# A change to a kernel

A Trainium2 kernel in raw Bass. Each change is traced through the code before it is run; then its result is given, and at the end why.

## The inputs

From the reference program:

~~~python
D_MODEL = 1024
BATCH = 1
SEQ = 1024
DEPTH = 2
GRID_W = 64
CTX_LEN = 256
HEAD_DIM = 64
N_FREQ = HEAD_DIM // 4
RET_HEADS = 4
SWA_Q_HEADS = 8
SWA_KV_HEADS = 2
GDN_HEADS = 4
RET_W = RET_HEADS * HEAD_DIM
SWA_W = SWA_Q_HEADS * HEAD_DIM
SWA_KV_W = SWA_KV_HEADS * HEAD_DIM
GDN_W = GDN_HEADS * HEAD_DIM
MIX_W = RET_W + SWA_W + GDN_W
IN_W = 4 * RET_W + SWA_W + 2 * SWA_KV_W + 4 * GDN_W + 4 * GDN_HEADS
WINDOW = 128
Q_BLOCK = 128
RET_CHUNK = 64
GDN_CHUNK = 64
CONV_W = 3
D_FF = ((8 * D_MODEL + 3 * 256 - 1) // (3 * 256)) * 256
ROPE_BASE = 10000.0
EPS = 1e-6
NEG_INF = -1e30
N_MOD = 6
kernel_name = 'hybrid_parallel_heads_dit_block'
_drawn_inputs = setup_inputs
def setup_inputs(seed: int = 0) -> dict:
    key = jax.random.key(seed)
    ks = jax.random.split(key, 20)
    def nrm(k, shape, scale):
        return jax.random.normal(k, shape, jnp.float32) * scale
    dt = jnp.exp(jax.random.uniform(ks[15], (DEPTH, 2, GDN_HEADS), jnp.float32,
                                    minval=np.log(1e-3), maxval=np.log(1e-1)))
    return {
        'x': nrm(ks[0], (BATCH, SEQ, D_MODEL), 1.0),
        'c': nrm(ks[1], (BATCH, D_MODEL), 1.0),
        'ctx': nrm(ks[2], (BATCH, CTX_LEN, D_MODEL), 1.0),
        'c_ctx': nrm(ks[3], (D_MODEL,), 1.0),
        'ada_w': nrm(ks[4], (DEPTH, D_MODEL, N_MOD * D_MODEL), 0.5 * D_MODEL ** -0.5),
        'ada_b': nrm(ks[5], (DEPTH, N_MOD * D_MODEL), 0.02),
        'norm_mix_w': 1.0 + nrm(ks[6], (DEPTH, D_MODEL), 0.02),
        'norm_ffn_w': 1.0 + nrm(ks[7], (DEPTH, D_MODEL), 0.02),
        'w_in': nrm(ks[8], (DEPTH, D_MODEL, IN_W), D_MODEL ** -0.5),
        'ret_rate': 5.0 + jnp.arange(RET_HEADS, dtype=jnp.float32) + nrm(ks[9], (DEPTH, 2, RET_HEADS), 0.1),
        'ret_norm_w': 1.0 + nrm(ks[10], (DEPTH, RET_W), 0.02),
        'swa_sinks': nrm(ks[11], (DEPTH, SWA_Q_HEADS), 1.0),
        'gdn_conv_w': nrm(ks[12], (DEPTH, CONV_W, 3 * GDN_W), CONV_W ** -0.5),
        'gdn_a_log': jnp.log(jax.random.uniform(ks[13], (DEPTH, 2, GDN_HEADS), jnp.float32,
                                                minval=1.0, maxval=16.0)),
        'gdn_dt_bias': dt + jnp.log(-jnp.expm1(-dt)),
        'gdn_norm_w': 1.0 + nrm(ks[14], (DEPTH, HEAD_DIM), 0.02),
        'w_out': nrm(ks[16], (DEPTH, MIX_W, D_MODEL), MIX_W ** -0.5),
        'w_ffn_in': nrm(ks[17], (DEPTH, D_MODEL, 2 * D_FF), D_MODEL ** -0.5),
        'w_ffn_out': nrm(ks[18], (DEPTH, D_FF, D_MODEL), D_FF ** -0.5),
        'final_norm_w': 1.0 + nrm(ks[19], (D_MODEL,), 0.02),
    }
def setup_inputs(seed=0):
    import zlib
    import numpy as np
    out = dict(_drawn_inputs(seed))
    spreads = {}
    factors = {'norm_mix_w': 7.427,
     'norm_ffn_w': 6.519,
     'ret_norm_w': 8.0,
     'swa_sinks': 8.0,
     'gdn_norm_w': 8.0,
     'final_norm_w': 2.833}
    for name, (base, spread) in spreads.items():
        noise = np.random.default_rng([zlib.crc32(name.encode()), seed]).standard_normal(out[name].shape)
        drawn = base * np.exp(spread * noise) if base else spread * noise
        out[name] = __import__('jax').numpy.asarray(drawn.astype(out[name].dtype))
    for name, factor in factors.items():
        out[name] = (out[name] * factor).astype(out[name].dtype)
    return out
~~~

## The kernel

This version passes the check below. Parts that the changes do not touch are left out, as marked.

~~~python
from contextlib import ExitStack
import numpy as np
import concourse.bass as bass
from concourse import mybir
ALU = mybir.AluOpType
ACT = mybir.ActivationFunctionType
AX = mybir.AxisListType
F32 = mybir.dt.float32
F32R = mybir.dt.float32r
P = 128
DM = 1024
KC = DM // P
# ... lines 13 to 17 left out
RH, SH, GH = 4, 8, 4
# ... lines 19 to 47 left out
    def sem(self, name):
        s = self.mem.enter_context(self.nc.semaphore(f"{self.name}_{name}"))
        self.sems.append(s)
        return s
# ... lines 52 to 60 left out
class Modulation:
    def __init__(self, nc, st, alloc, parts, cs, ada_w, ada_b, norms, ident, mods, first=None):
# ... lines 63 to 135 left out
    def gpsimd_begin(self, pool):
        pool.tensor_copy(self.pick, self.ident[:, 0:2]).then_inc(self.picked, 1)
        for quarter in range(1, 4):
            pool.wait_ge(self.picked, quarter)
            pool.tensor_tensor(self.pick, self.pick, self.ident[:, 32 * quarter:32 * quarter + 2], ALU.add).then_inc(self.picked, 1)
    def gpsimd_end(self, pool):
# ... lines 142 to 144 left out
        for i, (layer, first, n) in enumerate(self.parts):
# ... lines 146 to 148 left out
            pool.tensor_tensor(mod[:, first * KC:(first + n) * KC, :], self.product[:, here, :],
                               self.bias[:, here].unsqueeze(2).broadcast_to([P, n * KC, 2]), ALU.add).then_inc(self.mod_done, 1)
        pool.wait_ge(self.mod_done, len(self.parts))
        for j, (i, turn) in enumerate(self.scales):
            mod, amix, affn = self.mods[self.parts[i][0]]
            out = amix if turn == 1 else affn
            pool.tensor_scalar(out[:], mod[:, turn * KC:(turn + 1) * KC, :], 1.0, None, ALU.add).then_inc(self.plus_one, 1)
# ... lines 156 to 203 left out
def normed_from(nc, st, x, total, scale, mod, shift0, lo, hi_t, lo_t, ones, eps, ident, scaled, spread, sums):
    slices = token_slices(lo)
    root = st.sb("root", [P, TILES, 2])
    summed, rooted, inverted, laid = st.sem("summed"), st.sem("rooted"), st.sem("inverted"), st.sem("laid")
    scaled_s, rounded, h_ready, spread_s = st.sem("scaled"), st.sem("rounded"), st.sem("h_ready"), st.sem("spread")
# ... lines 209 to 211 left out
    def pe_norm(pe):
        for g in range(lo // P, TILES):
            mm = pe.matmul(sums[:, 2 * g:2 * g + 2], total[:, g * P:(g + 1) * P], ones[:, 0:2], start=True, stop=True)
        mm.then_inc(summed, 1)
# ... lines 216 to 218 left out
    def act_norm(act, first=None, second=None):
        act.activation(warm[:], eps[:], ACT.Sqrt)
        act.wait_ge(summed, 1)
        act.activation(root[:, whole, :], sums[:, 2 * whole.start:2 * TILES].rearrange("p (g a) -> p g a", a=2), ACT.Sqrt, bias=eps[:]).then_inc(rooted, 1)
# ... lines 223 to 232 left out
    def dve_norm(dve, first=None, second=None):
# ... lines 234 to 242 left out
        def scale_one(i):
# ... lines 244 to 248 left out
            if i >= 2:
                dve.wait_ge(h_ready, i - 1)
# ... lines 251 to 254 left out
        for i in range(parts):
# ... lines 256 to 261 left out
            dve.scalar_tensor_tensor(lo_t[:, k, t0:t0 + n], scaled[i % 2][:, 0:n], mod[:, shift0 + k, v:v + 1],
                                     hi_t[:, k, t0:t0 + n].bitcast(F32), ALU.add, ALU.subtract).then_inc(h_ready, 1)
            if i == KC - 1 and second:
                second(dve)
    return act_norm, pe_norm, dve_norm, h_ready
class Squares:
    def __init__(self, st, x, total, scratch, slices, name="", order=range(KC), form=None):
# ... lines 269 to 280 left out
    def gather(self, dve, m, s):
# ... lines 282 to 284 left out
        if m:
            dve.wait_ge(self.squared, i + 1)
            into = self.form(self.total[:, t0:t0 + n])
            dve.tensor_tensor(into, into, self.room(j, n), ALU.add).then_inc(self.gathered, 1)
def front(nc, layer, x, x_copy, w_in, proj, mod, amix, ones, eps, conv_w, small, mats, tri, pack, feat, diag, inv, tot, total):
    with Stage(nc, f"frt{layer}") as st:
# ... lines 291 to 317 left out
        act_norm, pe_norm, dve_norm, h_ready = normed_from(nc, st, x, kept, amix, mod, 0, 0, h_hi, h_lo, ones, eps, mats[:, C_ID, :], scaled_n, [b_s, b_D, b_g], b_h)
        taken["side"] = taken["kept"] = 0
        pr, before, after = [[carve("x", [768]) for _ in range(2)] for _ in range(3)]
# ... lines 321 to 341 left out
        s = signals(st, """x_kept set_in cw_in in_gates in_main0 in_main1 in_side0 in_side1 const expa alneg xa xn xe xl sp g bm be b1 beta
            gu sums es nt kt dsum e1 mb de c0 c1 c2 ca cb cv sq ss rt rn kh qh qg gv turned_g turned_d khT qhT prod_e prod_o lt at nk ktp ftd
# ... lines 344 to 370 left out
        half = 2 * TILES
# ... lines 372 to 377 left out
        def substitute(eng, d, step):
            summed, multiplied = s[f"summed{d}"], s[f"multiplied{d}"]
# ... lines 380 to 382 left out
            if step:
                eng.wait_ge(summed, step)
# ... lines 385 to 389 left out
            eng.tensor_tensor(xt[d][:, :, cols, behind], xt[d][:, :, cols, behind], share, ALU.subtract).then_inc(summed, 1)
        with nc.Block() as block:
            @block.sync
            def _(sp):
# ... lines 394 to 446 left out
                for q in range(SLOTS):
# ... lines 448 to 455 left out
                    if q == base(0) - 3:
                        if x_copy is not None:
                            wait(s["x_kept"], 16)
                        wait(h_ready, 3 * KC)
# ... lines 460 to 475 left out
                for d in range(2):
                    wait(s[f"summed{d}"], 31)
# ... lines 478 to 486 left out
            def _(act):
# ... lines 488 to 510 left out
                def part(phase, j):
# ... lines 512 to 524 left out
                    if phase == 1:
                        got("sums"); spent("nt", "kt", "qg")
# ... lines 527 to 543 left out
                for q in range(SLOTS):
# ... lines 545 to 547 left out
                    for phase, j in phases(q):
                        part(phase, j)
# ... lines 550 to 554 left out
            def _(pool):
                def first_weights():
                    for k in range(KC):
# ... lines 558 to 560 left out
                        pool.tensor_tensor(w_lo[:, k, :], raw[:, k, :], w_hi[:, k, :].bitcast(F32), ALU.subtract).then_inc(w_split, 1)
# ... lines 562 to 568 left out
                def part(phase, j):
# ... lines 570 to 585 left out
                for q in range(SLOTS):
# ... lines 587 to 589 left out
                    for phase, j in phases(q):
                        part(phase, j)
# ... lines 592 to 601 left out
            def _(dve):
                def split_lo(g):
                    for k in range(KC):
                        dve.wait_ge(w_rounded, g * KC + k + 1)
                        dve.tensor_tensor(w_lo[:, k, :], raw[:, k, :], w_hi[:, k, :].bitcast(F32), ALU.subtract).then_inc(w_split, 1)
# ... lines 607 to 612 left out
                def gates():
                    dve.wait_ge(s["in_gates"], 32)
                    dve.wait_ge(s["set_in"], 16)
                    dve.tensor_tensor(xa[:], ab[:, :, 0:8], over_tiles(dtb), ALU.add).then_inc(s["xa"], 1)
# ... lines 617 to 622 left out
                    dve.tensor_scalar(b1[:], be[:], 1.0, None, ALU.add).then_inc(s["b1"], 1)
# ... lines 624 to 626 left out
                    dve.scalar_tensor_tensor(xl[:], xa[:], 0.0, xl[:], ALU.max, ALU.add).then_inc(s["sp"], 1)
# ... lines 628 to 632 left out
                def part(phase, j):
# ... lines 634 to 641 left out
                    if phase == 0:
# ... lines 643 to 649 left out
                        dve.tensor_tensor(pr[u], pr[u], before[u], ALU.add).then_inc(s["ca"], 1)
                        got("ca", "c2")
                        dve.tensor_tensor(pr[u], pr[u], after[u], ALU.add).then_inc(s["cb"], 1)
                    if phase == 1:
                        got("sq"); spent("rt")
                        dve.tensor_reduce(ss[:], heads(sq, 8), AX.X, ALU.add).then_inc(s["ss"], 1)
# ... lines 656 to 688 left out
                for q in range(max(SOLVE, first_of[GROUPS - 2])):
# ... lines 690 to 692 left out
                    for phase, j in phases(q):
                        part(phase, j)
# ... lines 695 to 705 left out
            def _(pe):
                def project(q):
# ... lines 708 to 712 left out
                    for k in range(KC):
                        if q == first_of[g]:
                            pe.wait_ge(w_split, g * KC + k + 1)
                        if g == 0:
                            pe.wait_ge(h_ready, at * KC + k + 1)
# ... lines 718 to 722 left out
                def part(phase, j):
# ... lines 724 to 730 left out
                    if phase == 0:
# ... lines 732 to 735 left out
                        mm.then_inc(s["sums"], 1)
# ... lines 737 to 761 left out
                for q in range(SLOTS):
                    project(q)
                    for phase, j in phases(q):
                        part(phase, j)
class WeightUnits:
# ... lines 767 to 780 left out
    def rest(self, dve, u, n):
        dve.wait_ge(self.rounded[u], n + 1)
        dve.tensor_tensor(self.lo[u][:], self.raw[u][:], self.hi[u][:].bitcast(F32), ALU.subtract).then_inc(self.ready[u], 1)
# ... lines 784 to 789 left out
class TurnedNorm:
    def __init__(self, st, x, total, scale, mod, shift0, slices, groups, hi, lo, ones, eps, ident, scaled, spread, sums, form=lambda ap: ap, off=0):
        self.form, self.off = form, off
        self.x, self.total, self.scale, self.mod, self.shift0, self.slices, self.groups = x, total, scale, mod, shift0, slices, groups
        self.hi, self.lo, self.ones, self.eps, self.ident, self.scaled, self.spread, self.sums = hi, lo, ones, eps, ident, scaled, spread, sums
        self.root, self.warm = st.sb("root", [P, TILES, 2]), st.sb("warm", [P, 1])
        self.summed, self.rooted, self.inverted, self.laid = (st.sem(n) for n in ("summed", "rooted", "inverted", "laid"))
        self.scaled_s, self.rounded, self.h_ready, self.spread_s = (st.sem(n) for n in ("scaled", "rounded", "h_ready", "spread"))
# ... lines 798 to 806 left out
    def pe_sums(self, pe, g, gathered, value):
        pe.wait_ge(gathered, value)
        for i in range(self.whole(g).start, self.whole(g).stop):
            mm = pe.matmul(self.sums[:, 2 * i:2 * i + 2], self.total[:, i * P:(i + 1) * P], self.ones[:, 0:2], start=True, stop=True)
        mm.then_inc(self.summed, 1)
# ... lines 812 to 817 left out
    def act_root(self, act, g):
        w = self.whole(g)
        act.wait_ge(self.summed, g + 1)
        act.activation(self.root[:, w, :], self.sums[:, 2 * w.start:2 * w.stop].rearrange("p (g a) -> p g a", a=2), ACT.Sqrt, bias=self.eps[:]).then_inc(self.rooted, 1)
    def act_round(self, act, i):
        s, k = divmod(i, KC)
# ... lines 824 to 837 left out
    def dve_scale(self, dve, i):
        s, k = divmod(i, KC)
# ... lines 840 to 843 left out
        if i >= 2:
            dve.wait_ge(self.h_ready, i - 1)
        dve.scalar_tensor_tensor(self.scaled(i, n), self.form(self.x[:, k, t0:t0 + n]), self.scale[:, k, v:v + 1], self.form(self.spread[s][:, 0:n]),
                                 ALU.mult, ALU.mult).then_inc(self.scaled_s, 1)
    def dve_rest(self, dve, i):
        s, k = divmod(i, KC)
# ... lines 850 to 853 left out
        dve.scalar_tensor_tensor(self.form(self.lo(k)[:, tok]), self.scaled(i, n), self.mod[:, self.shift0 + k, v:v + 1],
                                 self.form(self.hi(k)[:, tok]).bitcast(F32), ALU.add, ALU.subtract).then_inc(self.h_ready, 1)
# ... lines 856 to 861 left out
def mixed_ffn(nc, layer, lo, x, x_copy, w_out, units, mod, affn, ones, eps, ident, total, ys, yr):
# ... lines 863 to 873 left out
    with Stage(nc, f"ffn{layer}") as st:
# ... lines 875 to 882 left out
        norm = TurnedNorm(st, x, total, affn, mod, 3 * KC, slices, [early_s, late_s], lambda k: h[0][k], lambda k: h[1][k], ones, eps, ident,
                          lambda i, n: halves[i % 2][:, 0:n], bank[1], st.ps("sums", [P, 2 * TILES]))
        h_ready = norm.h_ready
# ... lines 886 to 931 left out
        def dve_add(dve, i, m, g):
# ... lines 933 to 935 left out
            for s in group[g]:
# ... lines 937 to 939 left out
                dve.scalar_tensor_tensor(x[:, m, t0:t0 + ln], bank[u][s][:, 0:ln], mod[:, 2 * KC + m, v:v + 1], x[:, m, t0:t0 + ln],
                                         ALU.mult, ALU.add).then_inc(free[u][s], 1)
# ... lines 942 to 951 left out
        def dve_split(dve, n):
            if n < 7:
                hi, lo_w = stored(n)
                dve.wait_ge(m_rounded, n + 1)
                dve.tensor_tensor(lo_w, w.raw[1 - n % 2][:], hi.bitcast(F32), ALU.subtract).then_inc(m_ready, 1)
# ... lines 957 to 1014 left out
        def pe_first(pe):
            def unit(u, s, summing=False):
# ... lines 1017 to 1020 left out
                for k in range(KC):
                    if u == 0:
                        pe.wait_ge(h_ready, s * KC + k + 1)
# ... lines 1024 to 1060 left out
        def dve_up(dve, j, c, n, b):
            w.rest(dve, 0, n + 1)
            def rest(s):
                t0, ln = slices[s]
                dve.wait_ge(a_rounded, c * NS + s + 1)
                dve.tensor_tensor(a_lo[:, j, t0:t0 + ln], prod[:, t0:t0 + ln], a_hi[:, j, t0:t0 + ln].bitcast(F32),
                                  ALU.subtract).then_inc(a_ready, 1)
# ... lines 1068 to 1093 left out
        def dve_down(dve, n, b, m0, each, last):
            behind = None
            for u in range(2):
                for e in range(each):
                    i, use = e % 2, b + u * (each // 2) + e // 2
                    m = m0 + (u * each + e)
                    for s, (t0, ln) in enumerate(slices):
# ... lines 1101 to 1103 left out
                        dve.scalar_tensor_tensor(xs, bank[i][s][:, 0:ln], mod[:, bass.ds(m + 5 * KC, 1), v], xs,
                                                 ALU.mult, ALU.add).then_inc(free[i][s], 1)
# ... lines 1106 to 1181 left out
def two(ap):
    return ap.rearrange("p (a n) -> p a n", a=2)
SLOT = {"m1": 0, "m4": 0, "m7": 1, "m6": 2, "m2": 2, "m5": 3, "m3": 3}
PRODUCTS = ("m1", "m6", "m5", "m7", "m4", "m2", "m3")
WEIGHT = {"m1": "b11", "m6": "t2", "m5": "t1", "m7": "t3", "m4": "t4", "m2": "b21", "m3": "b22"}
# ... lines 1187 to 1193 left out
POSTED = counted(["u2", "u3", "u4", "c22", "c21", "prod2", "c11", "a_lo2", "c12", "prod1", "a_lo1"])
ACTED = counted(["m1c", "m5c", "silu2", "a_hi2", "silu1", "a_hi1"])
MADE = counted(PRODUCTS)
def blocked_ffn(nc, layer, lo, x, x_copy, w_out, units, mod, affn, ones, eps, ident, total, ys, yr):
    H = 512
# ... lines 1199 to 1212 left out
    with Stage(nc, f"ffn{layer}") as st:
        sums_of = [st.sb(f"s_{n}", [P, 3, 4, H], F32R) for n in ("hi", "lo")]
# ... lines 1215 to 1218 left out
        bank = [[st.ps(f"bank{i}{s}", [P, H]) for s in range(NS)] for i in range(2)]
        b_q, b_p, b_r, b_s = [st.ps(f"b_{n}", [P, H]) for n in "qprs"]
        strip = [x[:, 2 * i:2 * i + 2, 0:lo] for i in range(4)]
        operand = {"m1": lambda i: [h[n][i][:, at[0]] for n in range(2)], "m2": lambda i: [h[n][4 + i][:, at[0]] for n in range(2)],
                      "m3": lambda i: [h[n][i][:, at[1]] for n in range(2)], "m4": lambda i: [h[n][4 + i][:, at[1]] for n in range(2)],
                      "m5": lambda i: [sums_of[n][:, 0, i] for n in range(2)], "m6": lambda i: [sums_of[n][:, 1, i] for n in range(2)],
                      "m7": lambda i: [sums_of[n][:, 2, i] for n in range(2)]}
        place = {"m1": b_q, "m2": b_q, "m6": b_p, "m7": b_p, "m5": b_r, "m3": b_r, "m4": b_s}
        m1, u2, m5, u3 = strip
        t1, t2 = tall
        unit_of = lambda w, u: w[:, 2 * u:2 * u + 2].rearrange("p s n -> p (s n)")
        norm = TurnedNorm(st, x, total, affn, mod, 3 * KC, slices, [[0], [1]], lambda k: h[0][k], lambda k: h[1][k], ones, eps, ident,
                          lambda i, n: strip[2 + i % 2], bank[1], b_s, two, lo)
        h_ready = norm.h_ready
        sq_mix = [Squares(st, x, total, strip[0:2], [slices[s]], f"part{s}_", form=two) for s in range(NS)]
        squares = [Squares(st, x, total, strip[2 * s:2 * s + 2], [slices[s]], f"end{s}_", form=two) for s in range(NS)]
        full = [[st.sem(f"full{i}{s}") for s in range(NS)] for i in range(2)]
        free = [[st.sem(f"free{i}{s}") for s in range(NS)] for i in range(2)]
        a_rounded, a_ready = st.sem("a_rounded"), st.sem("a_ready")
        x_in = [st.sem(f"x_in{m}") for m in range(KC)]
        m_landed, w_landed = [[st.sem(f"{n}_landed{u}") for u in range(2)] for n in "mw"]
# ... lines 1240 to 1246 stand in the diff
        spots = [1, 1, 1, 1, 1, 1, 2]
        def early_steps(q):
            done = sum(spots[:max(q - 1, 0)])
            return list(norm.steps(0))[done:done + (spots[q - 1] if q else 0)]
        def pe_mix(pe, s, m):
            u = m % 2
            pe.wait_ge(m_ready, m + 1)
            if m >= 2:
                pe.wait_ge(free[u][s], m // 2)
            for k in range(KC):
                f = slice(k * P, (k + 1) * P)
                mm = three_passes(pe, bank[u][s][:], kept(0, m)[:, f], kept(1, m)[:, f], mixed_in(0, k)[:, at[s]], mixed_in(1, k)[:, at[s]],
                                  k == 0, k == KC - 1)
                if s == 1 and k == 4 and m == 0:
                    norm.pe_sums(pe, 0, sq_mix[0].gathered, gathers)
                if s == 1 and k == 4 and m == 1:
                    norm.pe_spread(pe, 0, free[1], MB)
            mm.then_inc(full[u][s], 1)
        def dve_add(dve, s, m):
            u = m % 2
            t0, ln = slices[s]
            dve.wait_ge(x_in[m], 16)
            dve.wait_ge(full[u][s], m // 2 + 1)
            dve.scalar_tensor_tensor(x[:, m, t0:t0 + ln], bank[u][s][:], mod[:, 2 * KC + m, 0:1], x[:, m, t0:t0 + ln],
                                     ALU.mult, ALU.add).then_inc(free[u][s], 1)
# ... lines 1272 to 1274 left out
        def dve_split(dve, m):
            dve.wait_ge(m_rounded, m + 1)
            dve.tensor_tensor(kept(1, m), raw[m % 2][:], kept(0, m).bitcast(F32), ALU.subtract).then_inc(m_ready, 1)
# ... lines 1278 to 1282 left out
        def dve_unit(dve, u, count):
            dve.wait_ge(w_rounded, count)
            dve.tensor_tensor(unit_of(w_lo, u), raw[u][:], unit_of(w_hi, u).bitcast(F32), ALU.subtract).then_inc(weighed, 1)
# ... lines 1286 to 1326 left out
        def pe_first(pe):
            def unit(u, s):
# ... lines 1329 to 1331 left out
                for k in range(KC):
                    if u == 0:
                        pe.wait_ge(h_ready, s * KC + k + 1)
# ... lines 1335 to 1363 left out
                act.wait_ge(free[1][s], MB + j + 1)
                act.activation(a_hi[:, j, at[s]], tall[s], ACT.Copy).then_inc(a_rounded, 1)
            act_unit(act, 1, j + 1, 2 * j + 3)
        def dve_up(dve, j):
            dve_unit(dve, 0, 2 * j + 3)
            for s in range(NS):
                dve.wait_ge(full[1][s], MB + j + 1)
                dve.wait_ge(free[0][s], MB + j + 1)
                dve.tensor_tensor(tall[s], tall[s], bank[1][s][:], ALU.mult).then_inc(free[1][s], 1)
            for s in range(NS):
                dve.wait_ge(a_rounded, j * NS + s + 1)
                dve.tensor_tensor(a_lo[:, j, at[s]], tall[s], a_hi[:, j, at[s]].bitcast(F32), ALU.subtract).then_inc(a_ready, 1)
            dve_unit(dve, 1, 2 * j + 4)
        def summed(i):
            x0 = strip[0 if i % 2 == 0 else 3]
            x1, x2 = (strip[1], strip[2]) if i % 2 == 0 else (strip[2], strip[1])
            return x0, x1, x2
        def block_sum(n):
            if n < 12:
                i, kind = divmod(n, 3)
                which = (0, 2, 1)[kind]
# ... lines 1385 to 1422 stand in the diff
        def dve_sum(dve, n):
            src, dst, count = block_sum(n)
            dve.wait_ge(s_rounded, n + 1)
            dve.tensor_tensor(two(dst[1]), src, two(dst[0]).bitcast(F32), ALU.subtract).then_inc(s_split, 1)
        def source(n):
            return {"b11": raw[0][:, 0:H], "b21": raw[0][:, H:DM], "t3": raw[1][:, 0:H], "b22": raw[1][:, H:DM], "t1": t1, "t2": t2, "t4": t2}[n]
        def slot_of(n):
            return {"b11": 0, "t4": 0, "t3": 1, "t2": 2, "b21": 2, "t1": 3, "b22": 3}[n]
        def emptied(g, j, n):
            if n in ("t4", "b21", "b22"):
                return after_use(g, {"t4": "m1", "b21": "m6", "b22": "m5"}[n], j)
            if j == 0:
                return after_use(g - 1, "d", 0 if n in ("b11", "t3") else 1)
            return after_use(g, {"b11": "m4", "t2": "m2", "t1": "m3", "t3": "m7"}[n], 0)
        def act_weight(act, g, j, n):
            if n in ("b11", "b21"):
                act.wait_ge(w_landed[0], (3 * g + j) * 16 + 16)
            elif n == "b22":
                act.wait_ge(w_landed[1], (3 * g + j) * 16 + 16)
            else:
                act.wait_ge(weighed, weighed_at(g, f"add_{n}", j))
            act.wait_ge(begun, emptied(g, j, n))
            act.activation(w_hi[:, slot_of(n)], source(n), ACT.Copy).then_inc(w_rounded, 1)
        def dve_weight(dve, g, j, n):
            k = slot_of(n)
            dve.wait_ge(w_rounded, rounded_at(g, n, j))
            dve.tensor_tensor(w_lo[:, k], source(n), w_hi[:, k].bitcast(F32), ALU.subtract).then_inc(weighed, 1)
        def dve_add_weights(dve, g, j, n):
# ... lines 1451 to 1459 left out
            dve.tensor_tensor(out, a, b, ALU.subtract).then_inc(weighed, 1)
        def pe_product(pe, g, j, n, start):
# ... lines 1462 to 1467 left out
            elif n == "m3":
                pe.wait_ge(acted, acted_at(c, "m5c"))
                pe.wait_ge(s_split, 16)
            elif not start:
                pe.wait_ge(posted, posted_at(c - 1, {"m1": "c11", "m6": "u3", "m5": "c12", "m4": "c21"}[n]))
            if n in ("m6", "m5"):
                pe.wait_ge(s_split, 12)
# ... lines 1475 to 1495 left out
                                                  j == 0, j == 1, begun if pair == 0 and s == 1 and i == 0 and j == 0 else None)
                            mm.then_inc(full[i][s], 1)
        def dve_down(dve, g, beside):
            n = 0
            for u in range(2):
                for pair in range(2):
                    for s in (1, 0):
                        t0, ln = slices[s]
                        for i in range(2):
                            m = 4 * u + 2 * pair + i
                            dve.wait_ge(full[i][s], MB + 2 + g * 4 + u * 2 + pair + 1)
                            dve.scalar_tensor_tensor(x[:, m, t0:t0 + ln], bank[i][s][:], mod[:, 5 * KC + m, 0:1], x[:, m, t0:t0 + ln],
                                                     ALU.mult, ALU.add).then_inc(free[i][s], 1)
                            beside(n, m, s)
                            n += 1
        def act_body(act, g, j, start, ahead, sums=False):
            c = turn(g, j)
            act_weight(act, g, j, "t3")
            if sums:
                act.wait_ge(s_split, 12)
            act.wait_ge(made, made_at(c, "m1"))
            if not start:
                act.wait_ge(posted, posted_at(c - 1, "prod1"))
            act.activation(m1, two(b_q[:]), ACT.Copy).then_inc(acted, 1)
            if sums:
                act_sum(act, 14)
            act_weight(act, g, j, "t4")
            act_weight(act, g, j, "b21")
            if sums:
                act_sum(act, 15)
                act.wait_ge(s_split, 15)
            act.wait_ge(made, made_at(c, "m5"))
            if not start:
                act.wait_ge(posted, posted_at(c - 1, "a_lo2"))
            act.activation(m5, two(b_r[:]), ACT.Copy).then_inc(acted, 1)
            act_weight(act, g, j, "b22")
            if ahead:
                act_weight(act, g, 1, "b11")
            else:
                act_unit(act, 0, 3 * g + 2, after_use(g, "m4", 1))
            act.wait_ge(posted, posted_at(c, "c21"))
            act.activation(u3, u3, ACT.Silu).then_inc(acted, 1)
            act.wait_ge(posted, posted_at(c, "prod2"))
            act.activation(two(a_hi[:, j, at[1]]), m5, ACT.Copy).then_inc(acted, 1)
            act.wait_ge(posted, posted_at(c, "c11"))
            act.activation(m1, m1, ACT.Silu).then_inc(acted, 1)
            if ahead:
                act_weight(act, g, 1, "t2")
                act_weight(act, g, 1, "t1")
            act.wait_ge(posted, posted_at(c, "prod1"))
            act.activation(two(a_hi[:, j, at[0]]), u2, ACT.Copy).then_inc(acted, 1)
            if not ahead:
                act_unit(act, 1, 3 * g + 2, after_use(g, "m3", 1))
        def dve_body(dve, g, j, ahead, sums=False):
            c = turn(g, j)
            dve_weight(dve, g, j, "t3")
# ... lines 1552 to 1563 stand in the diff
            dve.wait_ge(posted, posted_at(c, "u2"))
            if sums:
                dve.wait_ge(s_split, 16)
            dve.tensor_tensor(u3, u2, two(b_p[:]), ALU.add).then_inc(posted, 1)
            dve.wait_ge(acted, acted_at(c, "m5c"))
            dve.tensor_tensor(u2, u2, m5, ALU.add).then_inc(posted, 1)
            dve.wait_ge(posted, posted_at(c, "u3"))
            dve.tensor_tensor(m5, u3, m5, ALU.add).then_inc(posted, 1)
            dve.wait_ge(made, made_at(c, "m4"))
            dve.tensor_tensor(u3, u3, two(b_s[:]), ALU.add).then_inc(posted, 1)
            if ahead:
                dve_weight(dve, g, 1, "b11")
                dve_add_weights(dve, g, 1, "t1")
            else:
                dve_unit(dve, 0, rounded_at(g, "d", 0))
            dve.wait_ge(acted, acted_at(c, "silu2"))
            dve.wait_ge(posted, posted_at(c, "c22"))
            dve.tensor_tensor(m5, u3, m5, ALU.mult).then_inc(posted, 1)
            if ahead:
                dve_add_weights(dve, g, 1, "t2")
                dve_add_weights(dve, g, 1, "t3")
            dve.wait_ge(made, made_at(c, "m2"))
            dve.tensor_tensor(m1, m1, two(b_q[:]), ALU.add).then_inc(posted, 1)
            dve.wait_ge(acted, acted_at(c, "a_hi2"))
            dve.tensor_tensor(two(a_lo[:, j, at[1]]), m5, two(a_hi[:, j, at[1]]).bitcast(F32), ALU.subtract).then_inc(posted, 1)
# ... lines 1589 to 1592 left out
            dve.tensor_tensor(u2, u2, two(b_r[:]), ALU.add).then_inc(posted, 1)
            dve.wait_ge(acted, acted_at(c, "silu1"))
            dve.wait_ge(posted, posted_at(c, "c12"))
            dve.tensor_tensor(u2, m1, u2, ALU.mult).then_inc(posted, 1)
            if ahead:
                dve_weight(dve, g, 1, "t1")
            dve.wait_ge(acted, acted_at(c, "a_hi1"))
            dve.tensor_tensor(two(a_lo[:, j, at[0]]), u2, two(a_hi[:, j, at[0]]).bitcast(F32), ALU.subtract).then_inc(posted, 1)
            if not ahead:
                dve_unit(dve, 1, rounded_at(g, "d", 1))
        def next_weights(dve, g):
            def beside(n, m, s):
                if n == 8:
                    dve_weight(dve, g + 1, 0, "b11")
                if n in (9, 10, 11):
                    dve_add_weights(dve, g + 1, 0, f"t{n - 8}")
                if n == 15:
                    dve_weight(dve, g + 1, 0, "t2")
                    dve_weight(dve, g + 1, 0, "t1")
            return beside
        def act_ahead(act, g):
            for n in ("b11", "t2", "t1"):
                act_weight(act, g, 0, n)
# ... lines 1616 to 1625 stand in the diff
            behind = []
            def gather(m, s):
                if m >= 2:
                    dve.wait_ge(squares[s].gathered, m - 1)
                squares[s].gather(dve, m, 0)
            def beside(n, m, s):
                if behind:
                    gather(*behind.pop())
                behind.append((m, s))
            dve_down(dve, NG - 1, beside)
            gather(*behind.pop())
        def last_squares(act):
            for u in range(2):
                for pair in range(2):
                    for s in (1, 0):
                        for i in range(2):
                            act.wait_ge(free[i][s], MB + 2 + (NG - 1) * 4 + u * 2 + pair + 1)
                            squares[s].square(act, 4 * u + 2 * pair + i, 0)
        with nc.Block() as block:
            @block.sync
            def _(sp):
                for m in range(KC):
# ... lines 1648 to 1651 left out
                    sp.dma_start(raw[u][:], units[bass.ds(n * 2 + u, 1)].rearrange("a p n -> (a p) n")).then_inc(w_landed[u], 16)
                for u in range(2):
                    sp.wait_ge(m_ready, KC - 1 + u)
                    load(u, 0)
                for n in range(1, 3):
                    for u in range(2):
                        sp.wait_ge(weighed, 2 * n + u - 1)
                        load(u, n)
                with sp.Fori(1, NG) as g:
                    for u in range(2):
                        sp.wait_ge(weighed, weighed_at(g - 1, "d", u))
                        load(u, g * 3)
                    for j in range(2):
                        sp.wait_ge(weighed, weighed_at(g, "b21", j))
                        load(0, g * 3 + j + 1)
                        sp.wait_ge(weighed, weighed_at(g, "b22", j))
                        load(1, g * 3 + j + 1)
            @block.gpsimd
            def _(pool):
                for u in range(2):
                    pool.wait_ge(m_landed[u], 16)
# ... lines 1673 to 1688 stand in the diff
                act_sum(act, 13)
                act_weight(act, 1, 0, "t2")
                act_weight(act, 1, 0, "t1")
                act_body(act, 1, 0, True, True, True)
                act_body(act, 1, 1, False, False)
                with act.Fori(2, NG) as g:
                    act_ahead(act, g)
                    act_body(act, g, 0, False, True)
                    act_body(act, g, 1, False, False)
                last_squares(act)
            @block.vector
# ... lines 1700 to 1710 stand in the diff
                dve_down(dve, 1, next_weights(dve, 1))
                with dve.Fori(2, NG - 1) as g:
                    dve_body(dve, g, 0, True)
                    dve_body(dve, g, 1, False)
                    dve_down(dve, g, next_weights(dve, g))
                dve_body(dve, NG - 1, 0, True)
                dve_body(dve, NG - 1, 1, False)
                last_down(dve)
            @block.tensor
            def _(pe):
                for s, m in passes:
                    pe_mix(pe, s, m)
                pe_first(pe)
                pe_up(pe)
                pe_down(pe, 0)
                for j in range(2):
                    for n in PRODUCTS:
                        pe_product(pe, 1, j, n, j == 0)
                pe_down(pe, 1)
                with pe.Fori(2, NG) as g:
                    for j in range(2):
# ... lines 1732 to 1766 left out
def meet(nc, layer, proj, rope, small, mats, ksteps, qsteps, pack, inv, feat, tot, us, swq, swk, t0, k_raw, q_first, early):
    with Stage(nc, f"met{layer}") as st:
# ... lines 1769 to 1802 left out
        with nc.Block() as block:
# ... lines 1804 to 1923 left out
            def _(act):
# ... lines 1925 to 1932 left out
                def plain(t):
                    u, r = t % 2, t % NR
                    act.wait_ge(ins[r], (t // NR + 1) * 32)
                    if t >= 2:
                        act.wait_ge(o_pack[u], (t // 2) * 16)
                    act.activation(pk[u][:, T_RV:T_RV + 256], pr[r][:, V_R:V_R + 256], ACT.Copy).then_inc(s["rv"], 1)
# ... lines 1939 to 1949 left out
                plain(0)
# ... lines 1951 to 1957 left out
                for t in range(TILES):
# ... lines 1959 to 1962 left out
                    if t + 1 < TILES:
                        plain(t + 1)
# ... lines 1965 to 1974 left out
            def _(dve):
# ... lines 1976 to 1988 left out
                def rotate(t):
# ... lines 1990 to 1997 left out
                    if t == 0:
# ... lines 1999 to 2002 left out
                        dve.tensor_tensor(early.mask, eg[:, 0], eg[:, 1], ALU.add).then_inc(s["masked"], 1)
# ... lines 2004 to 2008 left out
                    dve.tensor_tensor(hot[:, 0:640], hot[:, 0:640], swp[u][:, 0:640], ALU.add)
                    side = lambda ap: ap[:, 640:1152].rearrange("p (u c n) -> p u c n", u=2, c=4)
                    dve.tensor_tensor(hp[:].rearrange("p (c u n) -> p u c n", c=4, u=2), side(hot), side(swp[u]), ALU.add).then_inc(s["rotated"], 1)
# ... lines 2012 to 2089 left out
        cut = lambda lo, n: room[:, at + lo:at + lo + n]
# ... lines 2091 to 2116 left out
def scan(nc, layer, pack, feat, us, o_ret, o_gdn, beside, early):
    with Stage(nc, f"scn{layer}") as st:
# ... lines 2119 to 2136 left out
        half = lambda a: slice(64 * a, 64 * a + 64)
# ... lines 2138 to 2143 left out
        with nc.Block() as block:
# ... lines 2145 to 2232 left out
            def _(dve):
# ... lines 2234 to 2238 left out
                def body(n, u, t, tb):
                    v = t % NG
                    for c in range(2):
# ... lines 2242 to 2245 left out
                        dve.tensor_tensor(z[:], b_z[:, 0:256], u_i[c][v][:], ALU.add).then_inc(s["z_done"], 1)
# ... lines 2247 to 2252 left out
                        for p in range(2):
                            at = lambda b: b[:].rearrange("p (d a n) -> p d a n", d=2, a=2)[half(p), :, :, half(p)]
                            dve.tensor_tensor(S[half(p), :, :, half(p)], Sg[half(p), :, :, half(p)], at(b_S), ALU.add).then_inc(s["S_done"], 1)
                        if c == 1:
                            dve.wait_ge(s["dR_sum"], t + 1)
                            dve.wait_ge(s["Rg_done"], t + 1)
                            for p in range(2):
                                at = lambda b: b[:].rearrange("p (d a n) -> p d a n", d=2, a=2)[half(p), :, :, half(p)]
                                dve.tensor_tensor(R[half(p), :, :, half(p)], Rg[half(p), :, :, half(p)], at(b_R), ALU.add).then_inc(s["R_done"], 1)
# ... lines 2262 to 2329 left out
def window(nc, layer, t0, proj, swq, sinks, mats, ys_hi, ys_lo, k_raw, q_first, early):
    NT = TILES - t0
    G = NT * SH
    with Stage(nc, f"win{layer}") as st:
# ... lines 2334 to 2341 left out
        part, shifted, esink, den, rden = [[st.sb(f"{n}{i}", [P, SH]) for i in range(2)] for n in ("part", "shifted", "esink", "den", "rden")]
# ... lines 2343 to 2361 left out
        with nc.Block() as block:
# ... lines 2363 to 2380 left out
            def _(pool):
                def queries(T):
# ... lines 2383 to 2387 left out
                    for u in range(2):
# ... lines 2389 to 2393 left out
                        pool.tensor_tensor(q_two[i][u][low], q_raw[i][u][low], q_two[i][u][low].bitcast(F32), ALU.subtract).then_inc(s["q_split"], 1)
# ... lines 2395 to 2401 left out
                for T in range(NT):
# ... lines 2403 to 2405 left out
                    pool.tensor_tensor(ys_lo[:, :, tok], yf[T % 2][:].rearrange("p (c n) -> p c n", c=4), ys_hi[:, :, tok].bitcast(F32),
                                       ALU.subtract).then_inc(s["y_split"], 1)
# ... lines 2408 to 2485 left out
            def _(dve):
                dve.tensor_scalar(edge[:, 0, :], mats[:, C_DIST, :], 0.0, NEG, ALU.is_lt, ALU.mult).then_inc(s["ready"], 1)
                dve.tensor_scalar(edge[:, 1, :], mats[:, C_DIST, :], 0.0, NEG, ALU.is_gt, ALU.mult).then_inc(s["ready"], 1)
                for u in range(2):
                    dve.wait_ge(s["k_rounded"], u + 1)
                    dve.tensor_tensor(k_lo[u][:], k_raw[u][:], k_hi[u][:].bitcast(F32), ALU.subtract).then_inc(s["k_split"], 1)
# ... lines 2492 to 2511 left out
                def shift(T):
# ... lines 2513 to 2516 left out
                    dve.tensor_tensor(shifted[i][:], sink[:], nmax[i][:], ALU.add).then_inc(s["shifts"], 1)
                def invert(T):
# ... lines 2519 to 2523 left out
                    dve.tensor_tensor(den[i][:], part[i][:], esink[i][:], ALU.add).then_inc(s["dens"], 1)
# ... lines 2525 to 2549 left out
            def _(act):
# ... lines 2551 to 2554 left out
                def exponentials(g):
# ... lines 2556 to 2563 left out
                    act.activation(prob[g % 2][:, 0:n + CTX], b_s[g % 2][:, 512 - n:512 + CTX], ACT.Exp, bias=nmax[i][:, h:h + 1],
                                   accum_out=part[i][:, h:h + 1]).then_inc(s["e_done"], 1)
# ... lines 2566 to 2600 left out
def gated(nc, layer, t0, proj, norm_w, mats, o_ret, o_gdn, yr_hi, yr_lo, eps, beside):
# ... lines 2602 to 2606 left out
    with Stage(nc, f"gate{layer}") as st:
# ... lines 2608 to 2614 left out
        s = signals(st, """set_in picks added squared turned silued summed rooted inverted spread normed gated rounded split""")
# ... lines 2616 to 2623 left out
        with nc.Block() as block:
# ... lines 2625 to 2636 left out
            def _(pool):
                m.gpsimd_begin(pool)
                for k, (g, i) in enumerate(UNITS):
                    o = (o_ret, o_gdn)[i]
                    pool.tensor_tensor(o[:, 0, :, tokens(g)], o[:, 0, :, tokens(g)], o[:, 1, :, tokens(g)], ALU.add).then_inc(s["added"], 1)
                m.gpsimd_end(pool)
            @block.tensor
            def _(pe):
# ... lines 2645 to 2652 left out
                def sums(k):
# ... lines 2654 to 2660 left out
                    mm.then_inc(s["summed"], 1)
# ... lines 2662 to 2674 left out
                sums(0)
                for k in range(NU):
                    if k + 1 < NU:
                        sums(k + 1)
# ... lines 2679 to 2685 left out
            def _(act):
# ... lines 2687 to 2691 left out
                def square(k):
                    g, i = UNITS[k]
                    act.wait_ge(s["added"], k + 1)
                    if k >= 2:
                        act.wait_ge(s["summed"], k - 1)
                    act.activation(sq[k % 2][:], (o_ret, o_gdn)[i][:, 0, :, tokens(g)], ACT.Square).then_inc(s["squared"], 1)
                def sqrt(k):
                    act.wait_ge(s["summed"], k + 1)
# ... lines 2700 to 2719 left out
            def _(dve):
# ... lines 2721 to 2744 left out
                def rest(k):
                    g, i = UNITS[k]
                    dve.wait_ge(s["rounded"], k + 1)
                    dve.tensor_tensor(yr_lo[:, chunk[i]:chunk[i] + 2, mixed(g)], yf[k % 2][:], yr_hi[:, chunk[i]:chunk[i] + 2, mixed(g)].bitcast(F32),
                                      ALU.subtract).then_inc(s["split"], 1)
# ... lines 2750 to 2758 left out
def final(nc, x, norm_w, out, ones, eps, ident, total):
    slices = token_slices(CTX)
    with Stage(nc, "fin") as st:
# ... lines 2762 to 2764 left out
        sums = st.ps("sums", [P, 2 * TILES])
        spread = [st.ps(f"spread{s}", [P, 512]) for s in range(2)]
        s = signals(st, "set_in summed rooted inverted laid spread done stored")
        whole = slice(CTX // P, TILES)
        tiles = lambda i: slice(slices[i][0] // P, (slices[i][0] + slices[i][1]) // P)
        with nc.Block() as block:
# ... lines 2771 to 2779 left out
            def _(act):
                act.activation(warm[:], eps[:], ACT.Sqrt)
                act.wait_ge(s["summed"], 1)
                act.activation(root[:, whole, :], sums[:, 2 * whole.start:2 * TILES].rearrange("p (g a) -> p g a", a=2), ACT.Sqrt,
                               bias=eps[:]).then_inc(s["rooted"], 1)
            @block.tensor
            def _(pe):
                for g in range(whole.start, TILES):
                    mm = pe.matmul(sums[:, 2 * g:2 * g + 2], total[:, g * P:(g + 1) * P], ones[:, 0:2], start=True, stop=True)
                mm.then_inc(s["summed"], 1)
# ... lines 2790 to 2827 left out
def program(nc, x_in, cs, ada_w, ada_b, norm_mix, norm_ffn, w_in, small, sinks, conv_w, mix_norm, w_out, w_ffn,
            final_norm, mats_in, tri_in, ksteps_in, qsteps_in, rope, out):
    scratch = lambda name, shape: nc.dram_tensor(name, shape, F32, kind="Internal").ap()
# ... lines 2831 to 2915 left out
def kernel(**inputs):
# ... lines 2917 to 2942 left out
    args = [nc.dram_tensor(k, v.shape, mybir.dt.from_np(v.dtype), kind="ExternalInput").ap() for k, v in arrays.items()]
    args.append(nc.dram_tensor("out", (P, KC, LAT), F32, kind="ExternalOutput").ap())
# ... lines 2945 to 2948 left out
~~~

## The check

Each version is built for the chip and then run in the instruction-level simulator with its race detector on. The run must end, and the outputs must be finite and agree with the reference within bounds. A version can fail by a data race, a semaphore race, a deadlock, NaN or inf, wrong values, a read of memory that it has not written, or a refusal by the build. The simulator fills memory that was never written with NaN and refuses most reads of bytes that still belong to an earlier tile. The race detector takes semaphore waits and drains, with what follows from them, as order. Queue order serves between TensorE's matmuls and transposes, except in the row-tile case below; on another engine it does not order a compute instruction's write after an earlier compute instruction's read, whatever the distance. It also counts as data races, when nothing orders them, two engines on one PSUM bank and 32-partition quadrant, reads included; two matmuls from different row tiles of one tiling mode into one bank and quadrant; and two Pool instructions in which different Q7 cores both read or both write the same 16 partitions, the cores being counted from each operand's start partition. A wait on an engine's compute instruction covers its earlier compute instructions. Most reads of SBUF or PSUM bytes last written under another tensor's name are refused, padding included.

## Change 1, to the kernel above

~~~diff
--- before.py
+++ after.py
@@ -1240,7 +1240,7 @@
         m_rounded, m_ready, weights_first = st.sem("m_rounded"), st.sem("m_ready"), st.sem("weights_first")
         w_rounded, weighed, begun = st.sem("w_rounded"), st.sem("weighed"), st.sem("begun")
         made, posted, acted = st.sem("made"), st.sem("posted"), st.sem("acted")
-        pooled, s_rounded, s_split = st.sem("pooled"), st.sem("s_rounded"), st.sem("s_split")
+        blocked, s_rounded, s_split = st.sem("blocked"), st.sem("s_rounded"), st.sem("s_split")
         kept = lambda half, m: sums_of[half][:].rearrange("p a i n -> p (a i n)")[:, m * DM:(m + 1) * DM] if m < 6 else (a_hi, a_lo)[half][:, m - 6]
         passes = [(s, m) for s in range(NS) for m in range(KC)]
         gathers = KC - 1
@@ -1385,38 +1385,42 @@
                 return summed(i)[(2, 1, 0)[kind]], [sums_of[half][:, which, i] for half in range(2)], 6 * i + 4 + kind
             i = n - 12
             return (m5, u3)[i % 2], [h[half][i][:, at[1]] for half in range(2)], 24 + 3 * i + 3
-        def pool_sums(pool):
-            pool.wait_ge(h_ready, 2 * KC)
+        def dve_make(dve, n, part=None):
             plain = lambda k, s: [two(h[half][k][:, at[s]]).bitcast(F32) for half in range(2)]
-            for i in range(4):
-                x0, x1, x2 = summed(i)
+            if n >= 12:
+                i = n - 12
+                y = (m5, u3)[i % 2]
+                dve.wait_ge(s_split, 12 + max(i - 1, 0))
+                dve.tensor_tensor(y, *plain(4 + i, 0), ALU.add).then_inc(blocked, 1)
+                for half in range(2):
+                    dve.wait_ge(blocked, 24 + 3 * i + 1 + half)
+                    dve.tensor_tensor(y, y, two(sums_of[half][:, 1, i]).bitcast(F32), ALU.subtract).then_inc(blocked, 1)
+                return
+            i, kind = divmod(n, 3)
+            x0, x1, x2 = summed(i)
+            if kind == 0 and part != 1:
                 if i >= 2:
-                    pool.wait_ge(s_split, 3 * (i - 2) + 3)
-                pool.tensor_tensor(x0, *plain(i, 0), ALU.add).then_inc(pooled, 1)
+                    dve.wait_ge(s_split, 3 * (i - 2) + 3)
+                dve.tensor_tensor(x0, *plain(i, 0), ALU.add).then_inc(blocked, 1)
                 if i:
-                    pool.wait_ge(pooled, 6 * i)
-                    pool.wait_ge(s_split, 3 * (i - 1) + 1)
-                pool.tensor_tensor(x1, *plain(i, 1), ALU.add).then_inc(pooled, 1)
+                    dve.wait_ge(blocked, 6 * i)
+                    dve.wait_ge(s_split, 3 * (i - 1) + 1)
+                dve.tensor_tensor(x1, *plain(i, 1), ALU.add).then_inc(blocked, 1)
+            if kind == 0 and part != 0:
                 if i:
-                    pool.wait_ge(s_split, 3 * (i - 1) + 2)
-                pool.tensor_tensor(x2, *plain(4 + i, 1), ALU.add).then_inc(pooled, 1)
-                pool.wait_ge(pooled, 6 * i + 3)
-                pool.tensor_tensor(x2, x1, x2, ALU.add).then_inc(pooled, 1)
-                pool.tensor_tensor(x1, x0, x1, ALU.subtract).then_inc(pooled, 1)
-                pool.wait_ge(pooled, 6 * i + 4)
-                pool.tensor_tensor(x0, x2, x0, ALU.subtract).then_inc(pooled, 1)
-            pool.wait_ge(s_split, 12)
-            for i in range(4):
-                y = (m5, u3)[i % 2]
-                if i >= 2:
-                    pool.wait_ge(s_split, 12 + i - 1)
-                pool.tensor_tensor(y, *plain(4 + i, 0), ALU.add).then_inc(pooled, 1)
-                for half in range(2):
-                    pool.wait_ge(pooled, 24 + 3 * i + 1 + half)
-                    pool.tensor_tensor(y, y, two(sums_of[half][:, 1, i]).bitcast(F32), ALU.subtract).then_inc(pooled, 1)
+                    dve.wait_ge(s_split, 3 * (i - 1) + 2)
+                dve.tensor_tensor(x2, *plain(4 + i, 1), ALU.add).then_inc(blocked, 1)
+                dve.wait_ge(blocked, 6 * i + 3)
+                dve.tensor_tensor(x2, x1, x2, ALU.add).then_inc(blocked, 1)
+            if kind == 1:
+                dve.wait_ge(blocked, 6 * i + 4)
+                dve.tensor_tensor(x1, x0, x1, ALU.subtract).then_inc(blocked, 1)
+            if kind == 2:
+                dve.wait_ge(blocked, 6 * i + 5)
+                dve.tensor_tensor(x0, x2, x0, ALU.subtract).then_inc(blocked, 1)
         def act_sum(act, n):
             src, dst, count = block_sum(n)
-            act.wait_ge(pooled, count)
+            act.wait_ge(blocked, count)
             if n >= 12:
                 act.wait_ge(begun, PLAIN - 1)
             act.activation(two(dst[0]), src, ACT.Copy).then_inc(s_rounded, 1)
@@ -1552,12 +1556,14 @@
             dve_add_weights(dve, g, j, "t4")
             dve_weight(dve, g, j, "t4")
             if sums:
-                dve_sum(dve, 14)
+                dve_make(dve, 14)
+                dve_make(dve, 15)
             dve.wait_ge(acted, acted_at(c, "m1c"))
             dve.wait_ge(made, made_at(c, "m6"))
             dve.tensor_tensor(u2, m1, two(b_p[:]), ALU.add).then_inc(posted, 1)
             dve_weight(dve, g, j, "b21")
             if sums:
+                dve_sum(dve, 14)
                 dve_sum(dve, 15)
             dve_weight(dve, g, j, "b22")
             dve.wait_ge(made, made_at(c, "m7"))
@@ -1616,10 +1622,16 @@
         def first_down(dve):
             ahead = next_weights(dve, 0)
             def beside(n, m, s):
-                if n in (5, 6, 7):
-                    dve_sum(dve, n + 4)
-                if n in (12, 15):
-                    dve_sum(dve, 12 if n == 12 else 13)
+                if n in (0, 4, 6, 7):
+                    dve_sum(dve, {0: 8, 4: 9, 6: 10, 7: 11}[n])
+                if n in (1, 2):
+                    dve_make(dve, 9, n - 1)
+                if n in (3, 5):
+                    dve_make(dve, 10 if n == 3 else 11)
+                if n in (12, 13):
+                    dve_make(dve, n)
+                if n in (14, 15):
+                    dve_sum(dve, n - 2)
                 ahead(n, m, s)
             dve_down(dve, 0, beside)
         def last_down(dve):
@@ -1673,16 +1685,15 @@
                     pool.sem_inc(weights_first, 1)
                 for m in range(KC):
                     pool.dma_start(x[:, m, lo:TOK], x_copy[:, m, lo:TOK]).then_inc(x_in[m], 16)
-                pool_sums(pool)
             @block.scalar
             def _(act):
                 act.activation(norm.warm[:], eps[:], ACT.Sqrt)
                 act_mix(act)
                 act_up(act, 0)
-                for n in range(6):
+                for n in range(9):
                     act_sum(act, n)
                 act_up(act, 1)
-                for n in range(6, 12):
+                for n in range(9, 12):
                     act_sum(act, n)
                 act_weight(act, 1, 0, "b11")
                 act_sum(act, 12)
@@ -1700,11 +1711,12 @@
             def _(dve):
                 dve_mix(dve)
                 dve_up(dve, 0)
-                for n in range(6):
-                    dve_sum(dve, n)
+                dve.wait_ge(h_ready, 2 * KC)
+                for n in range(9):
+                    dve_make(dve, n)
+                    if n:
+                        dve_sum(dve, n - 1)
                 dve_up(dve, 1)
-                for n in range(6, 9):
-                    dve_sum(dve, n)
                 first_down(dve)
                 dve_body(dve, 1, 0, True, True)
                 dve_body(dve, 1, 1, False)
~~~

### Trace

1. Hunks in order.
 - Semaphore `pooled` is renamed `blocked`.
 - `pool_sums` (Pool) becomes `dve_make(dve, n, part)` (Vector). It works on `strip[0..3]`, `h`, `sums_of`; `act_sum` now waits on `blocked`.
 - `dve_body`: with `sums`, `dve_sum(14)` is replaced at its place by `dve_make(14)` and `dve_make(15)`; `dve_sum(14)` moves after `dve_weight(…, "b21")`.
 - `first_down`: a new schedule of sums 8 to 13 and makes 9 to 13 over n = 0..15.
 - Pool: the call to `pool_sums` is dropped.
 - Scalar: sums 0..8 come before `act_up(act, 1)`, and 9..11 after it.
 - Vector: a wait on `h_ready`, makes 0..8 interleaved with sums 0..7, and the old sums 6..8 removed.

2. Rename and counts. For each i, kind 0 makes four increments (x0, x1, x2, then x2 = x1 + x2), kind 1 one and kind 2 one. That gives 6i+4, 6i+5, 6i+6, and `block_sum` returns `6 * i + 4 + kind`. For n >= 12 there are three increments, ending at 24 + 3i + 3, the other returned count. Only Vector increments `blocked`, so no other engine's increment can meet those waits. Closed.

3. Operands. Pool's `tensor_tensor` becomes Vector's over `strip` (in `x`), `h` and `sums_of`, which is `st.sb`. `strip` and `h` are used by Pool in the passing version, so none of these is in PSUM. No new tensor is allocated, so space is unchanged.

4. Vector after `dve_up(dve, 0)`. `dve.wait_ge(h_ready, 2 * KC)` asks for 16. `dve_up(0)` waits on `full[1][1]`, whose matmuls follow `pe.wait_ge(h_ready, s * KC + k + 1)` up to 16 for s = 1, so the wait is met.
 - i = 0: x0, x1, x2 = strips 0, 1, 2. make(0) leaves blocked = 4. make(1) waits 4 and leaves 5. sum(0) waits `s_rounded` 1, and ACT's sum 0 waits only 4. make(2) waits 5 and leaves 6. sum(1) follows.
 - i = 1: x0, x1, x2 = strips 3, 2, 1. make(3) writes strip 3, then waits blocked 6 and s_split 1 before strip 2, and s_split 2 before strip 1. sum(0) and sum(1) are already issued. Blocked becomes 10.
 - i = 2: make(6) waits s_split 3, blocked 12, s_split 4 and s_split 5. The loop issues sum(4) before make(6), so 5 is reachable.
 - The last trip is make(8), leaving blocked 18, then sum(7), leaving s_split 8.

5. Does any Vector write pass an earlier read? The race detector does not let queue order on Vector order a compute instruction's write after an earlier compute instruction's read, so each pair matters. x1 = x0 - x1 waits 6i+4, which covers x2 = x1 + x2. x0 = x2 - x0 waits 6i+5, which covers the read of x0 in kind 1. The next i overwrites x2's strip only after blocked 6i and the split that read it. Closed by those waits.

6. ACT in the same stretch: `act_up(act, 0)`, sums 0..8, `act_up(act, 1)`, sums 9..11. Sum 8 needs blocked 18, which Vector reaches before `dve_up(1)`; make(8) itself waits only blocked 17, besides its own order. No cycle.

7. `first_down`.
 - n = 0: sum(8), rounded before `act_up(1)`; s_split 9.
 - n = 1: make(9, 0) waits s_split 6, blocked 18, s_split 7.
 - n = 2: make(9, 1) waits s_split 8 and blocked 21, and leaves 22.
 - n = 3: make(10) leaves 23. n = 4: sum(9), whose ACT part needs 22.
 - n = 5: make(11) leaves 24. n = 6, 7: sums 10 and 11; s_split 12.
 - n = 8 to 11: b11 and the added weights.
 - n = 12: make(12) waits s_split 12, then blocked 25 and 26, leaving 27. n = 13: make(13) leaves 30.
 - n = 14, 15: sums 12 and 13. ACT runs b11, sum 12 (needs 27), sum 13 (needs 30), then t2 and t1, and `ahead(15)` comes after sum(13).
 `begun` at `PLAIN - 1` was already needed at n = 12 before the change, so moving that need to n = 14 asks for nothing earlier. Closed; blocked = 30 and s_split = 14 on leaving.

8. `dve_body(dve, 1, 0, True, True)` against `act_body(act, 1, 0, True, True, True)`; `sums` is true in both. ACT's order is: `act_weight(…, "t3")`; wait `s_split` 12; wait on `made` for m1; copy into `m1`; `if sums: act_sum(act, 14)`; `act_weight(act, g, j, "t4")`; b21; `act_sum(act, 15)`.
 Vector's order is: `dve_weight(…, "t3")`; `dve_add_weights(…, "t4")`; `dve_weight(dve, g, j, "t4")`; then `dve_make(dve, 14)`.

9. Can ACT pass sum 14 before Vector makes it? `block_sum(14)` has i = 2 and count 24 + 6 + 3 = 33. `act.wait_ge(blocked, count)` therefore needs 33. Blocked stands at 30, and only make(14) brings it from 30 to 33. ACT stops there after t3 and the m1 copy.

10. Can Vector reach make(14)? First comes `dve_weight(…, "t4")`, with `dve.wait_ge(w_rounded, rounded_at(g, n, j))`. The t4 rounding is the `act.activation(w_hi[:, slot_of(n)], …).then_inc(w_rounded, 1)` of `act_weight(…, "t4")`, which sits behind `act_sum(14)` in ACT's program. `rounded_at` is left out, but `dve_weight` subtracts that t4 `w_hi`, so its count must include that rounding. No other engine is shown incrementing `w_rounded`; the printed increment is ACT's. Vector therefore waits for ACT's t4, while ACT waits for Vector's make(14).

11. Could another party break the cycle? Pool no longer makes the sums: the diff removes its call. Before the change Pool supplied count 33 independently, so ACT's sum 14 could precede t4 and Vector's split could follow it. PE increments neither `blocked` nor, in any printed line, `w_rounded`. No diff hunk alters `act_body`. The cycle stands on every schedule.

12. Remaining places. make(14) would wait s_split 13, already met, and make(15) 14, so their operands are sound but not reached. Moving `dve_sum(14)` after b21 is harmless in itself. Later rounds run with `sums` false.

13. Weighing: steps 4 to 7 close, so execution reaches group 1. There ACT waits for `blocked` 33 and Vector waits for the t4 rounding, and neither can proceed. This is certain rather than a matter of timing. The forecast is a deadlock in the first `dve_body`, with no earlier fault found.

Verdict before the run: it deadlocks (chance of passing: 3 in 100).

### Result

The version deadlocked.

~~~text
DeadlockException: Deadlock detected!
simulate(): machine quiescent with 47 timeline(s) still parked — deadlock:
  core 0 I-26249: parked on SemWait { wait: SyncWait { sync_type: semaphore, id: 155, ant_name: Some("ffn1_blocked"), wait_mode: sem_ge_imm, wait_value: Some(33), wait_reg: None }, receive_overhead_ns: 4 }
  core 0 I-26893: parked on SemWait { wait: SyncWait { sync_type: semaphore, id: 149, ant_name: Some("ffn1_w_rounded"), wait_mode: sem_ge_imm, wait_value: Some(11), wait_reg: None }, receive_overhead_ns: 7 }
  core 0 I-28307: parked on SemWait { wait: SyncWait { sync_type: semaphore, id: 153, ant_name: Some("ffn1_posted"), wait_mode: sem_ge_imm, wait_value: Some(1), wait_reg: None }, receive_overhead_ns: 29 }
[cut]
~~~

## Trying a fix

Steps 8 to 11 found this fault: `ffn1_blocked` at 33 is ACT's sum 14. `ffn1_w_rounded` at 11 is Vector's wait for t4, the eleventh rounding: six units, b11, t2, t1, t3, t4. The third line, `ffn1_posted` at 1, is likely PE's m7; the rest is cut. `dve_make(dve, 14)` must precede the t4 wait.

~~~diff
--- before.py
+++ after.py
@@ -1555,7 +1555,8 @@
             dve_weight(dve, g, j, "t3")
             dve_add_weights(dve, g, j, "t4")
+            if sums:
+                dve_make(dve, 14)
             dve_weight(dve, g, j, "t4")
             if sums:
-                dve_make(dve, 14)
                 dve_make(dve, 15)
             dve.wait_ge(acted, acted_at(c, "m1c"))
~~~

Make 14 needs only s_split 13 and its own earlier increments, and lifts blocked to 33; ACT then rounds sum 14 and t4. Make 15 still precedes ACT's sum 15, and sum 14's split precedes ACT's wait for s_split 15. No count or space changes, and m5 is free once sum 12 is split. The remaining risk is a race in `dve_make` that the deadlock hid, but its waits cover the strips' reuse. Chance of passing: 89 in 100.

The patched version passed the check.

The pass confirms that making sum 14 before Vector's wait for the t4 rounding cures the deadlock, with no wait added; the patched version was not run on a chip. The change keeps its Vector sums and gives up only the place of `dve_make(dve, 14)` behind the t4 split. Sum 14 could instead be rounded after b21 in `act_body`. That `ffn1_posted` is m7's wait is a guess at left-out lines.

## Why change 1 failed

The rule is that no wait in front of a producer may need what its consumer issues only after waiting for that product. It follows from each engine's program order. Before the change Pool made the block sums in a program of its own, with no wait on `w_rounded`, and that protected the same Scalar order.

The Trainium skill's page on debugging hangs names an unsatisfiable set of semaphore waits as a cause of kernel hangs, so a chip would hang too (not run).

The trace in hindsight. The forecast was right, and steps 8 to 10 decided it. The result settles the doubt in step 10 about the left-out `rounded_at`: Vector is parked on `ffn1_w_rounded`, at a count that is t4's.

The counts of steps 4, 7 and 9 recompute: `blocked` is 18 after nine makes, 24 after make 11 and 30 after make 13. Step 12's remark that makes 14 and 15 are sound in their operands agrees with the pass of the patched version.

To carry over. When work moves from an independent engine into one that already exchanges semaphores with the consumer, walk both programs side by side and check that no wait before the moved producer needs an instruction that the consumer issues only after waiting for that product.
